# A change to a kernel

A Trainium2 kernel in Tile. Each change is traced through the code before it is run; then its result is given, and at the end why.

## The inputs

From the reference program:

~~~python
D_MODEL = 1024
BATCH = 1
SEQ = 2048
DEPTH = 1
DEC_BATCH = 1
DEC_SEQ = 256
PAST_LEN = 128
HEAD_DIM = 64
M_HEADS = 8
M_WIDTH = M_HEADS * HEAD_DIM
A_HEADS = 8
A_KV_HEADS = 2
A_WIDTH = A_HEADS * HEAD_DIM
KV_WIDTH = A_KV_HEADS * HEAD_DIM
MIX_WIDTH = M_WIDTH + A_WIDTH
N_GATES = 4 * M_HEADS
IN_COLS = 4 * M_WIDTH + N_GATES + A_WIDTH + 2 * KV_WIDTH
D_FF = 2816
CONV_W = 3
GRID_W = 64
CHUNK = 64
Q_BLOCK = 128
ROPE_THETA = 10000.0
EPS = 1e-6
kernel_name = "hybrid_mlstm_gqa_convffn_encoder"
_drawn_inputs = setup_inputs
def setup_inputs(seed: int = 0) -> dict:
    key = jax.random.key(seed)
    ks = jax.random.split(key, 20)
    nrm = jax.random.normal
    f32 = jnp.float32
    forget_bias = jnp.tile(jnp.linspace(3.0, 6.0, M_HEADS, dtype=f32), 2)
    b_gates = jnp.concatenate([
        0.1 * nrm(ks[0], (DEPTH, 2 * M_HEADS), f32),
        forget_bias[None] + 0.1 * nrm(ks[1], (DEPTH, 2 * M_HEADS), f32),
    ], axis=-1)
    conv_center = jnp.array([0.0, 1.0, 0.0], f32).reshape(1, 3, 1)
    return {
        "x_prompt": nrm(ks[2], (BATCH, SEQ, D_MODEL), f32),
        "x_sample": nrm(ks[3], (DEC_BATCH, DEC_SEQ, D_MODEL), f32),
        "w_in": nrm(ks[4], (DEPTH, D_MODEL, IN_COLS), f32) * D_MODEL ** -0.5,
        "b_gates": b_gates,
        "mh_norm_w": 1.0 + 0.05 * nrm(ks[5], (DEPTH, M_WIDTH), f32),
        "q_norm_w": 1.0 + 0.05 * nrm(ks[6], (DEPTH, HEAD_DIM), f32),
        "k_norm_w": 1.0 + 0.05 * nrm(ks[7], (DEPTH, HEAD_DIM), f32),
        "w_out": nrm(ks[8], (DEPTH, MIX_WIDTH, D_MODEL), f32) * MIX_WIDTH ** -0.5,
        "norm1_w": 1.0 + 0.05 * nrm(ks[9], (DEPTH, D_MODEL), f32),
        "norm2_w": 1.0 + 0.05 * nrm(ks[10], (DEPTH, D_MODEL), f32),
        "w_up": nrm(ks[11], (DEPTH, D_MODEL, 2 * D_FF), f32) * D_MODEL ** -0.5,
        "conv_w": conv_center + 0.3 * nrm(ks[12], (DEPTH, CONV_W, 2 * D_FF), f32),
        "conv_b": 0.01 * nrm(ks[13], (DEPTH, 2 * D_FF), f32),
        "w_down": nrm(ks[14], (DEPTH, D_FF, D_MODEL), f32) * D_FF ** -0.5,
        "final_norm_w": 1.0 + 0.05 * nrm(ks[15], (D_MODEL,), f32),
    }
def setup_inputs(seed=0):
    import zlib
    import numpy as np
    out = dict(_drawn_inputs(seed))
    spreads = {}
    factors = {'q_norm_w': 8.0, 'k_norm_w': 8.0, 'conv_b': 7.639, 'mh_norm_w': 3.215}
    for name, (base, spread) in spreads.items():
        noise = np.random.default_rng([zlib.crc32(name.encode()), seed]).standard_normal(out[name].shape)
        drawn = base * np.exp(spread * noise) if base else spread * noise
        out[name] = __import__('jax').numpy.asarray(drawn.astype(out[name].dtype))
    for name, factor in factors.items():
        out[name] = (out[name] * factor).astype(out[name].dtype)
    return out
~~~

## The kernel

This version passes the check below. Parts that the changes do not touch are left out, as marked.

~~~python
from contextlib import ExitStack
import numpy as np
import concourse.bass as bass
import concourse.tile as tile
from concourse import mybir
from concourse.masks import make_identity
F32 = mybir.dt.float32
F32R = mybir.dt.float32r
AF = mybir.ActivationFunctionType
ALU = mybir.AluOpType
AX = mybir.AxisListType
PSUM = bass.MemoryType.PSUM
DRAM = bass.MemoryType.DRAM
P = 128
D = 1024
NCC = D // P
T1, T2 = 2048, 256
T = T1 + T2
NT = T // P
NT1 = T1 // P
HD = 64
FF = 2816
NFC = FF // P
EPS = 1e-6
NEG = -1e30
ACOL = 2048
MPRI = 2000
STORE = "sync"
SCB = 2
MB = 2
MJ = 1
BLK = 768
BT = 256
NB = T // BT
NTB = 8
CX = 6
WU = {1: 2, 2: 4}
NX0 = 2
NPC = 1
WSTEP = 2
MXE = 2
LASTP = 3
OW3 = 3
OTB = 3
MXB = 8
LAGO = 2
AB = 3
NH = 386
NW = 2 * NH + 1
DT = (0, 2 * NH, 2 * NH + BLK, T)
APRI = 1000
WB = 8
RST = 512
QZB = 1
S1B = 2
DMB = 3
KWB = 2
CSTEPS = 52
ORDER = (0, 1, 2, 3, 4, 5, 8, 6, 7)
TDVE = 6
LEAD = 1.3
WD = 4
YB = 4
UB = 6
RW = 4
PO = 4
PB = 4
PEB = 2
XB = 4
PLAG = 3
ZT = 3
SG = 3
RS = 2
TP = 4
V, G = "vector", "gpsimd"
P1 = ((V, V),) * 7
LOP = ()
DLAG = 6
SEGS = ((0, NT1), (NT1, NT))
def f32(ap):
    return ap.bitcast(F32)
class Ctx:
    pass
def rstd_of(g, pool, ms, n, name):
    nc = g.nc
    r = pool.tile([P, n], F32, tag="rstd", name=name)
    nc.gpsimd.tensor_scalar(r, ms, EPS, None, ALU.add)
    nc.gpsimd.tensor_tensor(r, r, g.mhalf[:, 0:n], ALU.pow)
    return r
def split(g, hi, lo, src, r, col=None):
    nc = g.nc
    nc.sync.dma_start(r, src)
    nc.scalar.activation(hi, r, AF.Copy, scale=1.0 if col is None else col)
    if col is None:
        nc.vector.tensor_tensor(lo, r, f32(hi), ALU.subtract)
    else:
        nc.vector.scalar_tensor_tensor(lo, r, col, f32(hi), ALU.mult, ALU.subtract)
def load_split(g, hi, lo, src, pool, name, step, col=None, bufs=2):
    n = src.shape[-1]
    for k in range(0, n, step):
        r = pool.tile([P, step], F32, tag="raw", name=f"{name}_{k}", bufs=bufs)
        split(g, hi[:, k:k + step], lo[:, k:k + step], src[:, k:k + step], r, col)
def rstd_bc(g, sp, pp, sqs, n, ptag, name, bufs=1, act=False):
    nc = g.nc
    k = n // P
    ps = pp.tile([P, 512], F32, tag=ptag, name="rs_" + name, bufs=bufs)
    for t in range(k):
        for i, sq in enumerate(sqs):
            nc.tensor.matmul(ps[:, 504 + 2 * t:506 + 2 * t], sq[:, t * P:(t + 1) * P], g.ones, start=i == 0,
                             stop=i == len(sqs) - 1)
    r = sp.tile([P, 4], F32, tag="rcol", name="rcol_" + name)[:, 0:k]
    if act:
        sr = sp.tile([P, 4], F32, tag="rcol0", name="rcol0_" + name, bufs=1)[:, 0:k]
        nc.scalar.activation(sr, ps[:, 504:504 + 2 * k].rearrange("p (t o) -> p t o", o=2)[:, :, 0], AF.Sqrt, bias=g.eps)
    nc.vector.tensor_scalar(r, ps[:, 504:504 + 2 * k].rearrange("p (t o) -> p t o", o=2)[:, :, 0], EPS, None, ALU.add)
    if act:
        v, r = r, sr
        u = sp.tile([P, 4], F32, tag="rcol1", name="rcol1_" + name, bufs=1)[:, 0:k]
        nc.vector.reciprocal(r, r)
        nc.vector.scalar_tensor_tensor(u, r, -0.5, r, ALU.mult, ALU.mult)
        nc.vector.tensor_tensor(u, u, v, ALU.mult)
        nc.vector.scalar_tensor_tensor(r, u, 1.5, r, ALU.add, ALU.mult)
    else:
        nc.gpsimd.tensor_tensor(r, r, g.mhalf[:, 0:k], ALU.pow)
    for t in range(k):
        nc.tensor.matmul(ps[:, t * P:(t + 1) * P], r[:, t:t + 1].to_broadcast([P, P]), g.ident, start=True, stop=True)
    return ps[:, 0:n]
def phase_a(g, tc, sw, st_x, after_x, after_mm, after_pj):
    nc = g.nc
    with ExitStack() as st:
        sp = st.enter_context(tc.tile_pool(name="a_s", bufs=2, reuse_waits="tile"))
        cp = st.enter_context(tc.tile_pool(name="a_c", bufs=1, reuse_waits="tile"))
        pp = st.enter_context(tc.tile_pool(name="a_p", bufs=2, space=PSUM, reuse_waits="tile"))
        st_f = st.enter_context(ExitStack())
        wp = st_f.enter_context(tc.tile_pool(name="a_w", bufs=1, reuse_waits="tile"))
        sf = st_f.enter_context(tc.tile_pool(name="a_f", bufs=2, reuse_waits="tile"))
        st_j = st.enter_context(ExitStack())
        pj_ = st_j.enter_context(tc.tile_pool(name="a_j", bufs=2, space=PSUM, reuse_waits="tile"))
        sx = st_x.enter_context(tc.tile_pool(name="a_x", bufs=2, side="right", reuse_waits="tile"))
        pp.tile([P, 2, P], F32R, tag="pk", name="place_pk")
        pj_.tile([P, 1024], F32, tag="pj", name="place_pj", bufs=3)
        qkw = cp.tile([P, 2, HD], F32, name="qkw")
        rot = cp.tile([P, 2, HD], F32, name="rot")
        tab = cp.tile([P, NT1, 2, 2, HD], F32, name="tab")
        bgb = cp.tile([P, 32], F32, name="bgb")
        gps = [cp.tile([P, 2, 64], F32, name=f"gp{k}") for k in range(3)]
        ws = [wp.tile([P, 2, 800], F32R, name=f"w_a{c}") for c in range(NCC)]
        nTs, ms1 = {}, {}
        order = list(range(NT1, NT)) + list(range(NT1))
        first = [sw.tile([P, D], F32, tag="w", name=f"first{k}", bufs=WB) for k in range(8)]
        xw = [first[k].rearrange("p (c t) -> p c t", c=NCC) for k in range(NX0)]
        def front(i):
            b, o = i // 2, i % 2
            nT = nTs[i] = sf.tile([P, NCC, 2, P], F32R, tag="nT", name=f"n1T{i}", bufs=3)
            n = order.index(i)
            x = xw[n] if n < NX0 else sx.tile([P, NCC, P], F32, tag="x", name=f"x{i}", bufs=3)
            nc.sync.dma_start(x, g.xA[i])
            nc.scalar.activation(nT[:, :, 0, :], x, AF.Copy)
            nc.vector.tensor_tensor(nT[:, :, 1, :], x, f32(nT[:, :, 0, :]), ALU.subtract)
        def norm(i):
            b, o = i // 2, i % 2
            xr = sx.tile([P, D], F32, tag="xr", name=f"xr{i}", bufs=2)
            nc.sync.dma_start(xr, g.xR[i])
            g.st.dma_start(g.n1_d[b, :, :, o], f32(nTs[i]))
            z = sp.tile([P, 2], F32, tag="ms1", name=f"ms1_{i}", bufs=4)
            nc.scalar.activation(xr, xr, AF.Square, scale=1.0 / 32.0, accum_out=z[:, 0:1])
            nc.gpsimd.tensor_scalar(z[:, 0:1], z[:, 0:1], EPS, None, ALU.add)
            nc.gpsimd.tensor_scalar(z[:, 1:2], z[:, 0:1], EPS, None, ALU.mult)
            nc.gpsimd.tensor_tensor(g.rt[:, i:i + 1], z[:, 0:1], g.mhalf[:, 0:1], ALU.pow)
            ms1[i] = z
        def weights(cs):
            for c in cs:
                r = first[NX0 + c] if NX0 + c < 8 else sx.tile([P, D], F32, tag="x", name=f"ra{c}", bufs=3)
                split(g, ws[c][:, 0, :], ws[c][:, 1, :], g.w_a[c], r[:, 0:800], g.n1w[:, c:c + 1])
# ... lines 175 to 189 left out
        def tables2(n):
            eng = nc.vector if n.start < TDVE else nc.gpsimd
            for a in (1, 0):
                for r, t in enumerate((qkw, rot)):
                    eng.tensor_tensor(tab[:, n, a, r, :], tab[:, n, 0, r, :],
                                            t[:, a:a + 1, :].to_broadcast([P, n.stop - n.start, HD]), ALU.mult)
        def mm(*tiles):
            pjs = [pj_.tile([P, 1024], F32, tag="pj", name=f"pj{i}", bufs=3) for i in tiles]
# ... lines 198 to 209 left out
        def post1(i, pj):
            ri = g.rt[:, i:i + 1]
            u = pj[:, 0:640].rearrange("p (h d) -> p h d", d=HD)
            xh = sp.tile([P, 10, HD], F32, tag="xh", name=f"xh{i}", bufs=1)
            nc.scalar.activation(xh, u, AF.Square, scale=0.125)
            v = sp.tile([P, 2, 2, HD], F32R, tag="v", name=f"v{i}", bufs=2)
# ... lines 216 to 220 left out
            ms = sp.tile([P, 10], F32, tag="ms10", name=f"ms10_{i}")
            nc.vector.tensor_reduce(ms, xh, AX.X, ALU.add)
            r = sp.tile([P, 10], F32, tag="rstd", name=f"rqk{i}")
# ... lines 224 to 228 left out
            t1 = sp.tile([P, 10, HD], F32, tag="t1", name=f"t1_{i}")
            t2 = sp.tile([P, 10, HD], F32, tag="t2", name=f"t2_{i}", bufs=1)
# ... lines 231 to 235 left out
                    def half(t, z):
                        return t.rearrange("p h (r z f) -> p h r z f", r=2, z=2)[:, :, :, z, :]
# ... lines 238 to 242 left out
            qz = sp.tile([P, 8, P], F32R, tag="qz", name=f"qz{i}", bufs=2)
# ... lines 244 to 246 left out
            kz = sp.tile([P, 2, P], F32R, tag="kz", name=f"kz{i}", bufs=1)
# ... lines 248 to 250 left out
        def gates(i0, n):
            f = g.gtm[:, i0:i0 + n, 1, :]
            t4 = sp.tile([P, 4, 4, 16], F32, tag="t4", name=f"t4_{i0}", bufs=1)
# ... lines 254 to 264 left out
            for i in range(i0, i0 + n):
# ... lines 266 to 268 left out
                pg = pp.tile([40, 2, P], F32, tag="pk", name=f"pg{i}")
# ... lines 270 to 276 left out
        def post2(i, kz):
            pk = pp.tile([P, 2, P], F32R, tag="pk", name=f"pk{i}")
            kT = sp.tile([P, 2, P], F32R, tag="kT", name=f"kT{i}")
            for a in range(2):
                nc.tensor.transpose(pk[:, a, :], kz[:, a, :], g.identr)
            nc.scalar.activation(kT, f32(pk), AF.Copy)
            nc.scalar.dma_start(g.k_d[:, :, i * P:(i + 1) * P].rearrange("g p t -> p g t"), f32(kT))
# ... lines 284 to 320 left out
def gate_math(g, tc):
# ... lines 322 to 330 left out
    with ExitStack() as st:
        sp = st.enter_context(tc.tile_pool(name="g_s", bufs=1, side="right", reuse_waits="tile"))
        pp = st.enter_context(tc.tile_pool(name="g_p", bufs=1, space=PSUM, side="right", reuse_waits="tile"))
        def tmt(name):
            return sp.tile([P, NT, 2, 8], F32, name=name)
        def select(name, pattern, base, cm):
            t = sp.tile([P, P], F32, name=name)
            nc.gpsimd.memset(t, 1.0)
            nc.gpsimd.affine_select(out=t, in_=t, compare_op=ALU.is_ge, fill=0.0, base=base, pattern=pattern,
                                    channel_multiplier=cm)
            return t
# ... lines 342 to 344 left out
        lfc = sp.tile([P, 2, NT, 8], F32, name="lfc")
        nc.gpsimd.tensor_copy(lfc.rearrange("p b n h -> p n b h"), gt[:, :, 1])
        pb = pp.tile([P, 2, NT, 8], F32, tag="pb", name="pb")
# ... lines 348 to 356 left out
        mt = sp.tile([P, 2, NT, 8], F32, name="mt")
        for i0 in range(0, NT, 6):
            pt = pp.tile([P, 6, 64], F32, tag="pt", name=f"gpt{i0}")
# ... lines 360 to 363 left out
        nm = sp.tile([P, 2, NT, 8], F32, name="nm")
        nc.vector.tensor_tensor(nm, b.rearrange("p n b h -> p b n h"), mt, ALU.subtract)
        pe = []
        for d in range(2):
            pe.append(pp.tile([P, 2, NT, 8], F32, tag="pb" if d else "pt", name=f"pe{d}"))
# ... lines 369 to 372 left out
        mp, nml = sp.tile([P, 2, NT, 8], F32, name="mp"), sp.tile([P, 2, NT, 8], F32, name="nml")
# ... lines 374 to 379 left out
        def tok(k):
            return g.tm[:, :, k].rearrange("p n b h -> p b n h")
# ... lines 382 to 385 left out
        nc.scalar.activation(tok(3), mt, AF.Exp, scale=-1.0)
# ... lines 387 to 393 left out
        nmp = sp.tile([P, NT, 17], F32, name="nmp")
# ... lines 395 to 397 left out
        for i0 in range(0, NT, 4):
            n = min(4, NT - i0)
            pt = pp.tile([17, 4, P], F32, tag="pt", name=f"gnt{i0}")
            for i in range(i0, i0 + n):
                nc.tensor.transpose(pt[:, i - i0, :], nmp[:, i], g.ident)
            st_ = sp.tile([17, 4, P], F32, tag="nst", name=f"nst{i0}", bufs=2)
            nc.scalar.activation(st_[:, 0:n], pt[:, 0:n], AF.Copy)
            g.st.dma_start(g.nm_d[i0:i0 + n].rearrange("n r l -> r n l"), st_[:, 0:n])
def attention(g, tc, s1, s2, pp):
    nc = g.nc
    sp = s1
# ... lines 409 to 415 left out
    def load_kv(grp, k0, k1, after=None):
# ... lines 417 to 419 left out
        sp = s2 if n == NT1 else s1
        kv[(grp, k0)] = parts = []
        for t0 in range(0, n, 4):
            m = min(4, n - t0)
            s = f"{n}_{t0}"
            kk = sp.tile([P, m * P], F32R, tag="kk" + s, name=f"kk{grp}_{s}", bufs=1)
            kl1 = sp.tile([65, m * P], F32R, tag="kl1" + s, name=f"kl1{grp}_{s}", bufs=1)
            vv = sp.tile([P, m, P], F32R, tag="vv" + s, name=f"vv{grp}_{s}", bufs=1)
            vl = sp.tile([P, m, HD], F32R, tag="vl" + s, name=f"vl{grp}_{s}", bufs=1)
# ... lines 429 to 442 left out
    def part(s):
        t, r = 0, []
        for q in s.qs:
            r.append((t, q))
            t += q[2] - q[1]
        return r
    qzs = {}
    def load_q(n):
        if n in qzs or n >= len(hbs):
            return
        t = 0
        qz = qzs[n] = sp.tile([P, 4, P], F32R, tag="qz", name=f"bq{n}", bufs=QZB)
        for h, q0, q1 in hbs[n][1]:
            nc.sync.dma_start(f32(qz[:, t:t + q1 - q0]), g.q_d[h, q0:q1].rearrange("n p d -> p n d"))
            t += q1 - q0
    def prep(n):
# ... lines 459 to 469 left out
        pq = pp.tile([P, 1024], F32R, tag="sc", name="pq" + s.nm)
# ... lines 471 to 473 left out
        s.qq = sp.tile([P, 512], F32R, tag="qq", name="qq" + s.nm, bufs=2)
        nc.scalar.activation(s.qq[:, 0:s.N], f32(pq[:, 0:s.N]), AF.Copy)
        s.qm = sp.tile([65, 512], F32R, tag="qm", name="qm" + s.nm, bufs=2)
        nc.scalar.activation(s.qm[0:HD, 0:s.N], f32(pq[0:HD, 0:s.N]), AF.Copy)
        s.mx = sp.tile([P, 4, 2], F32, tag="mx", name="mx" + s.nm, bufs=2)
# ... lines 479 to 482 left out
    def maxstep(s):
        t0, z0 = s.todo.pop(0)
        ps = pp.tile([P, 1024], F32, tag="sc", name=f"px{s.nm}_{t0}_{z0}")
# ... lines 486 to 497 left out
    def prep2(s):
        nq = s.nq
        s.m4 = sp.tile([P, 4], F32, tag="m4", name="m4" + s.nm, bufs=2)
        nc.vector.tensor_reduce(s.m4[:, 0:nq], s.mx[:, 0:nq, 0:s.nsp], AX.X, ALU.max)
        m4r = sp.tile([P, 4], F32R, tag="m4r", name="m4r" + s.nm, bufs=2)
        nc.vector.tensor_scalar(m4r[:, 0:nq], s.m4[:, 0:nq], -1.0, None, ALU.mult)
        pr = pp.tile([P, 1024], F32, tag="sc", name="pr" + s.nm)
        for t in range(nq):
            nc.tensor.matmul(pr[:, t * P:(t + 1) * P], m4r[:, t:t + 1].to_broadcast([P, P]), g.identr, start=True,
                             stop=True)
        nc.scalar.activation(s.qm[HD:HD + 1, 0:s.N], pr[HD:HD + 1, 0:s.N], AF.Copy)
    def scores(s, kp):
        kk, kl1 = s.kv[kp // 2][0:2]
        ps = pp.tile([P, 1024], F32, tag="sc", name=f"ps{s.nm}_{kp}")
# ... lines 512 to 516 left out
        pe = sp.tile([P, 1024], F32, tag="pe", name=f"pe{s.nm}_{kp}", bufs=PEB)
        x = sp.tile([P, 2, 1024], F32R, tag="px", name=f"xx{s.nm}_{kp}", bufs=XB)
# ... lines 519 to 522 left out
    def values(s, kp, x):
        if kp == 0:
            s.pv = pp.tile([P, 512], F32, tag="pv", name="pv" + s.nm, bufs=1)
        vv, vl = s.kv[kp // 2][2:4]
        for z in range(2):
            kt = 2 * kp + z
            x1, x2 = (x[:, a, z * 512:(z + 1) * 512] for a in range(2))
            nc.tensor.matmul(s.pv, vv[:, kt % 4, :], x1, start=kt == 0, stop=False)
            nc.tensor.matmul(s.pv[0:HD], vl[:, kt % 4, :], x1, start=False, stop=False)
            nc.tensor.matmul(s.pv, vv[:, kt % 4, :], x2, start=False, stop=kt == s.nk - 1)
    def fin1(s):
        s.o1 = sp.tile([P, 256], F32, tag="o1", name="o1" + s.nm, bufs=1)
        if s.n == len(hbs) - 3:
            g.hold = s.o1
        s.rs = sp.tile([P, 256], F32, tag="rs", name="rs" + s.nm, bufs=1)
        for z in range(2):
            for r, o in ((0, s.o1), (HD, s.rs)):
                nc.scalar.activation(o[HD * z:HD * z + HD], s.pv[r:r + HD, 256 * z:256 * z + 256], AF.Copy)
# ... lines 541 to 563 left out
    def drain():
        b, kp, x = pend.pop(0)
        values(b, kp, x)
        if kp == b.nk // 2 - 1:
            fin1(b)
            fins.append(b)
# ... lines 570 to 574 left out
        for kp in range(nkp):
# ... lines 576 to 597 left out
def mlstm(g, tc, s1, sp, sw, sn, pj_, pm):
    nc = g.nc
    mhw = s1.tile([P, 4], F32, tag="mhw", name="mhw", bufs=1)
# ... lines 601 to 605 left out
    def weights(p):
        s = Pair()
        s.p = p
        s.hs = slice(2 * p, 2 * p + 2)
        s.w = [sw.tile([P, 2, 512], F32R, tag="w", name=f"wm{p}_{c}", bufs=WB) for c in range(NCC)]
        for c in range(NCC):
            load_split(g, s.w[c][:, 0, :], s.w[c][:, 1, :], g.w_m[p, c], g.raw, f"rm{p}_{c}", RST,
                       g.n1w[:, c:c + 1])
        s.kT, s.qb, s.va, s.C, s.kw = [], [], [], [], {}
        for i in range(NT):
            s.C.append(sp.tile([P, 2, 65], F32, tag="C", name=f"C{p}_{i}", bufs=NT))
        for b in range(NB):
            s.kT.append(s1.tile([P, BT], F32, tag="kT", name=f"mkT{p}_{b}", bufs=NB))
            s.qb.append(s1.tile([P, 2, 2, P], F32, tag="qb", name=f"qb{p}_{b}", bufs=NB))
            s.va.append(s1.tile([P, 2, 2, 65], F32, tag="va", name=f"va{p}_{b}", bufs=NB))
        return s
    def steps():
        for c in range(NCC):
            for o in range(2):
                for k, ah in enumerate(((0, 0), (0, 1), (1, 0))):
                    yield c, o, k, ah
    def proj(s, b):
        nm = f"{s.p}_{b}"
        nT = [sn.tile([P, 2, 2, P], F32R, tag="nT", name=f"mn{nm}_{c}", bufs=NTB) for c in range(NCC)]
        for c in range(NCC):
            nc.sync.dma_start(f32(nT[c]), g.n1_d[b, :, c])
        pj = pj_.tile([P, 2, BT], F32, tag="mj", name="mj" + nm, bufs=MJ)
# ... lines 633 to 640 left out
        og = s1.tile([P, 2, P], F32, tag="og", name="og" + nm, bufs=1)
        pv = pj_.tile([P, 2, BT], F32, tag="mj", name="mv" + nm, bufs=MJ)
# ... lines 643 to 652 left out
    def proj_halves(s, b, w0, name):
        nm = f"{s.p}_{b}"
        nT = [sn.tile([P, 2, 2, P], F32R, tag="nT", name=f"{name}n{nm}_{c}", bufs=NTB) for c in range(NCC)]
        for c in range(NCC):
            nc.sync.dma_start(f32(nT[c]), g.n1_d[b, :, c])
        pj = pj_.tile([P, 2, BT], F32, tag="mj", name=name + nm, bufs=MJ)
        for c, o, k, (a, h) in steps():
            nc.tensor.matmul(pj[:, o].rearrange("p (n t) -> p n t", t=P), s.w[c][:, a, w0 + o * P:w0 + (o + 1) * P], nT[c][:, :, h, :],
                             start=(c + o + k == 0), stop=(c == NCC - 1 and k == 2 and o == 1))
        return pj
    def proj_kv(s, b):
        pj = proj_halves(s, b, 0, "mj")
        nc.scalar.activation(s.kT[b], pj[:, 0], AF.Copy)
        s.vT = s1.tile([P, BT], F32, tag="og", name=f"vT{s.p}_{b}", bufs=1)
        nc.scalar.activation(s.vT, pj[:, 1], AF.Copy)
    def vback(s, b):
        pt = pm.tile([P, 2, P], F32, tag="m", name=f"mvt{s.p}_{b}")
        for o in range(2):
            nc.tensor.transpose(pt[:, o], s.vT[:, o * P:(o + 1) * P], g.ident)
        for o in range(2):
            nc.scalar.activation(s.va[b][:, o, :, 0:64], pt[:, o].rearrange("p (h d) -> p h d", h=2), AF.Copy,
                                 scale=g.rt[:, 2 * b + o:2 * b + o + 1])
        nc.gpsimd.memset(s.va[b][:, :, :, 64:65], 1.0)
    def proj_qo(s, b):
# ... lines 677 to 681 left out
        og = s.og[b] = s1.tile([P, BT], F32, tag="ogT", name=f"ogT{s.p}_{b}", bufs=OTB)
        rb = s1.tile([P, 2, P], F32, tag="og", name=f"rb{b}", bufs=1)
        nc.sync.dma_start(rb, g.nm_d[2 * b:2 * b + 2, 16].unsqueeze(0).to_broadcast([P, 2, P]))
        nc.vector.tensor_tensor(og, pj[:, 1], rb.rearrange("p n t -> p (n t)"), ALU.mult)
        nc.scalar.activation(og, og, AF.Tanh, scale=0.5)
        w = mhw[:, s.p:s.p + 1]
        nc.vector.tensor_scalar(og, og, w, w, ALU.mult, ALU.add)
    def projT(s, b):
        nm = f"{s.p}_{b}"
        pt = pm.tile([P, 2, P], F32, tag="m", name="mt" + nm)
        for o in range(2):
            nc.tensor.transpose(pt[:, o], s.kT[b][:, o * P:(o + 1) * P], g.ident)
        kt = s1.tile([P, 2, P], F32, tag="kt", name="mkt" + nm, bufs=1)
        nc.scalar.activation(kt, pt, AF.Copy)
        for o in range(2):
            i = 2 * b + o
            kw = s.kw[i] = s1.tile([P, 2, 2, 64], F32, tag="kw", name=f"kw{s.p}_{i}", bufs=KWB)
# ... lines 699 to 701 left out
    def upd(s, i):
        nm = f"{s.p}_{i}"
        kw = s.kw.pop(i)
        pu = pm.tile([P, 2, 130], F32, tag="m", name="mu" + nm)
# ... lines 706 to 714 left out
    def recur(s):
        for (c0, c1) in SEGS:
            for k in range(c1 - c0 - 1):
                for d in range(2):
                    c = c0 + k if d == 0 else c1 - 1 - k
                    nx = c + 1 if d == 0 else c - 1
                    nc.vector.scalar_tensor_tensor(s.C[nx][:, d, :], s.C[c][:, d, :], g.dec[:, s.p, d, c:c + 1],
                                                   s.C[nx][:, d, :], ALU.mult, ALU.add)
    def out_a(s, i):
        nm = f"{s.p}_{i}"
        o = Pair()
        o.dm = sp.tile([P, 2, 2, P], F32, tag="dm", name="dm" + nm, bufs=DMB)
# ... lines 727 to 735 left out
        if s.p < LASTP:
            if i % 2 == 0:
                s.og = s1.tile([P, 2, P], F32, tag="ogT", name="ogr" + nm, bufs=OTB)
# ... lines 739 to 741 left out
    def out_b(s, i, o):
        nm = f"{s.p}_{i}"
        pS = pm.tile([P, 2, P], F32, tag="m", name="mS" + nm)
# ... lines 745 to 750 left out
        pI = pm.tile([P, 2, 2, 65], F32, tag="m", name="mI" + nm)
# ... lines 752 to 754 left out
        o.s1 = sp.tile([P, 2, 2, 65], F32, tag="s1", name="s1" + nm, bufs=S1B)
        nc.vector.tensor_tensor(o.s1, pI.rearrange("p h d e -> p d h e"),
                                tm[:, i, 2, :, s.hs].unsqueeze(3).to_broadcast([P, 2, 2, 65]), ALU.mult)
    def out_c(s, i, o):
        nm = f"{s.p}_{i}"
        s1 = o.s1
        pN = pm.tile([P, 2, 2, 65], F32, tag="m", name="mN" + nm)
# ... lines 762 to 765 left out
        dn = sp.tile([P, 2, 2], F32, tag="dn", name="dn" + nm, bufs=4)
# ... lines 767 to 771 left out
        hh = o.hh = sp.tile([P, 2, 64], F32, tag="hh", name="hh" + nm, bufs=DLAG)
        nc.vector.tensor_tensor(hh, s1[:, 0, :, 0:64], s1[:, 1, :, 0:64], ALU.add)
        ms = sp.tile([P, 2], F32, tag="mms", name="mms" + nm, bufs=4)
# ... lines 775 to 780 left out
    def out_d(s, b, os2):
        nm = f"{s.p}_{b}"
        pT = pm.tile([P, 2, P], F32, tag="m", name="mT" + nm)
        for k, o in enumerate(os2):
            nc.tensor.transpose(pT[:, k], o.hh.rearrange("p h d -> p (h d)"), g.ident)
        mx = sp.tile([P, 2, P], F32, tag="mmx", name="mmx" + nm, bufs=1)
        if s.p < LASTP:
            nc.scalar.activation(mx, pT, AF.Copy, scale=mhw[:, s.p:s.p + 1])
        else:
            nc.vector.tensor_tensor(mx.rearrange("p n t -> p (n t)"), pT.rearrange("p n t -> p (n t)"), s.og[b], ALU.mult)
        (nc.scalar if s.p < LASTP else nc.sync).dma_start(g.mix_d[b, :, s.p], mx.rearrange("p n t -> p (n t)"))
# ... lines 792 to 843 left out
def phase_c(g, sn, sp, pp, wps):
# ... lines 845 to 847 left out
    def weights(c):
        wo.append([wps[c // 4].tile([P, 2, 512], F32R, tag="w", name=f"wo{c}_{k}", bufs=WB) for k in range(2)])
        for k, w in enumerate(wo[c]):
            t = g.raw.tile([P, 512], F32, tag="raw", name=f"ro{c}_{k}", bufs=2)
            split(g, w[:, 0, :], w[:, 1, :], g.w_out[0, c * P:c * P + P, 512 * k:512 * k + 512], t)
    def mix(b, c):
        if ORDER.index(b) % 2:
            m = sp.tile([P, 2, BT], F32R, tag="mx", name=f"cmx{b}_{c}", bufs=MXB)
        else:
            m = sn.tile([P, 2, BT], F32R, tag="nT", name=f"cmx{b}_{c}", bufs=NTB)
        if (b, c) == (ORDER[6], 0):
            nc.gpsimd.tensor_copy(m[0:1, 1, 0:1], g.hold[0:1, 0:1])
        nc.sync.dma_start(f32(m[:, 1]), g.mix_d[b, :, c])
        nc.scalar.activation(m[:, 0], f32(m[:, 1]), AF.Copy)
        nc.vector.tensor_tensor(m[:, 1], f32(m[:, 1]), f32(m[:, 0]), ALU.subtract)
        return m
    def loads(b):
        return [mix(b, c) for c in range(NCC - 1)]
    def loads2(b, mx):
        mx.append(mix(b, NCC - 1))
        i = ORDER.index(b)
        if i == NB - 1:
            x = [f32(sp.tile([P, 2, BT], F32R, tag="mx", name=f"cx{b}_{z}", bufs=MXB)) for z in range(4)]
        else:
            x = [sp.tile([P, 2, BT], F32, tag="x", name=f"cx{b}_{z}", bufs=CX) for z in range(2 if i == NB - 3 else 4)]
            x += [g.raw.tile([P, 512], F32, tag="raw", name=f"cx{b}_{z}", bufs=2).rearrange("p (o t) -> p o t", o=2)
                  for z in range(len(x), 4)]
        for z in range(4):
            nc.sync.dma_start(x[z], g.xT[b, :, 2 * z:2 * z + 2])
        return x
    def mm(b, zs, mx):
        pos = [pp.tile([P, 2, BT], F32, tag="po", name=f"po{b}_{z}") for z in zs]
        for cs in ((range(NCC),) if len(zs) == 1 else (range(NCC - 1), (NCC - 1,))):
            for po, z in zip(pos, zs):
                for o in range(2):
                    n = slice(((2 * z + o) % 4) * P, ((2 * z + o) % 4 + 1) * P)
                    for c in cs:
                        for k, (a, h) in enumerate(((0, 0), (0, 1), (1, 0))):
                            nc.tensor.matmul(po[:, o], wo[c][z // 2][:, a, n], mx[c][:, h, :],
                                             start=c + o + k == 0, stop=c == NCC - 1 and o == 1 and k == 2)
                    if o == 0 and len(zs) == 1:
                        yield None
        return pos
    def post(b, z, x, po, acc):
        nc.vector.tensor_tensor(x[z], po, x[z], ALU.add)
        g.st.dma_start(g.x1_d[b, :, 2 * z:2 * z + 2], x[z])
        q = acc if z == 0 else sp.tile([P, 2, BT], F32, tag="sq", name=f"csq{b}_{z}", bufs=1)
        nc.scalar.activation(q, x[z], AF.Square, scale=1.0 / 32.0)
        if z == 3 and b == ORDER[-1]:
            g.last_sq = q
        elif z:
            nc.vector.tensor_tensor(acc, acc, q, ALU.add)
    def tail(b, x, acc):
        if b == ORDER[-1]:
            sqs = [acc[:, 0], acc[:, 1], g.last_sq[:, 0], g.last_sq[:, 1]]
        else:
            nc.vector.tensor_tensor(acc[:, 0], acc[:, 0], acc[:, 1], ALU.add)
            sqs = [acc[:, 0]]
        r = rstd_bc(g, sp, pp, sqs, BT, "r", f"c{b}", act=b == ORDER[-1])
        for z in range(4):
            for o in range(2):
                nc.vector.scalar_tensor_tensor(x[z][:, o], x[z][:, o], g.n2w[:, 2 * z + o:2 * z + o + 1],
                                               r, ALU.mult, ALU.mult)
            (nc.gpsimd if b == ORDER[-1] else g.st).dma_start(g.n2_d[:, 2 * z:2 * z + 2, b * BT:(b + 1) * BT], x[z])
        g.normed.add(b)
# ... lines 913 to 918 left out
    for i, b in enumerate(ORDER):
        yield 2 * b
        mx = pre.pop(b) if b in pre else loads(b)
        x = loads2(b, mx)
        if i + 1 < NB and i + 1 != 6 and 2 * ORDER[i + 1] in g.mixed5:
            pre[ORDER[i + 1]] = loads(ORDER[i + 1])
        for zs in ((0, 1), (2,), (3,)) if i == NB - 2 else ((0,), (1,), (2,), (3,)):
            pos = yield from mm(b, zs, mx)
            if zs[0] == 0:
                if prev is not None:
                    tail(*prev)
                acc = sp.tile([P, 2, BT], F32, tag="acc", name=f"cacc{b}", bufs=1)
            for z, po in zip(zs, pos):
                post(b, z, x, po, acc)
            if zs[-1] < 3:
                yield None
        prev = (b, x, acc)
    g.c_end = lambda: tail(*prev)
OPS = ("11", "21", "t2", "t1", "t3", "22", "t4")
EARLY, MID, LATE = OPS[:3], OPS[3:4], OPS[4:]
ND = T // BLK
NG = NFC // 2
SMB = 4
ACB = 2
SQB = 4
WSD = ("t2", "t1", "t3", "22")
DOPS = ("11", "21", "22", "t1", "t3", "t2", "t4")
def n2_ops(pool, b, which):
    return {k: pool.tile([P, NCC // 2, 2, NH], F32R, tag="n" + k, name=f"n{k}_{b}", bufs=1) for k in which}
# ... lines 948 to 961 left out
SUMS = {"t1": (0, 0), "t3": (0, 1), "t4": (1, 0), "t2": (1, 1)}
def n2_sums(g, pool, b, c, engs=("vector",) * 4):
    nc = g.nc
    n = (DT[b + 1] - DT[b]) // 2
    rs = []
    for k in range(2):
        r = pool.tile([P, D], F32, tag="raw", name=f"rn{b}_{c}_{k}", bufs=RW)[:, 0:2 * n].rearrange("p (h t) -> p h t", h=2)
        nc.sync.dma_start(r, g.n2_d[:, c + NCC // 2 * k, DT[b]:DT[b + 1]].rearrange("p (h t) -> p h t", h=2))
        rs.append(r)
    (b11, b12), (b21, b22) = ((r[:, 0], r[:, 1]) for r in rs)
    for eng, (o, p, q) in zip(engs, ((b11, b12, b11), (b12, b22, b12), (b22, b22, b11), (b21, b21, b22))):
        getattr(nc, eng).tensor_tensor(o, p, q, ALU.subtract)
    for k in range(2):
        g.st.dma_start(g.n2t_d[b, k, :, c, :, 0:n], rs[k])
def w_sums(g, sa, a11, a12, a21, a22, dst, nm):
    nc = g.nc
    h = D // 2
    x, y = (sa.tile([P, D], F32, tag="sum", name=f"tw{k}_{nm}", bufs=SMB) for k in range(2))
    t2, t1, t3, t4 = x[:, 0:h], x[:, h:D], y[:, 0:h], y[:, h:D]
    for o, p, q, op in ((t1, a21, a22, ALU.add), (t2, t1, a11, ALU.subtract),
                        (t3, a11, a21, ALU.subtract), (t4, a12, t2, ALU.subtract)):
        nc.vector.tensor_tensor(o, p, q, op)
    for k, t in enumerate((x, y)):
        g.st.dma_start(dst[:, 2 * k:2 * k + 2], t.rearrange("p (k n) -> p k n", k=2))
    return x, y
def split_w(g, pool, src, nm):
    nc = g.nc
    m = src.shape[-1] // (D // 2)
    w = pool.tile([P, m, 2, NCC // 2, P], F32R, tag=f"w{m}", name="w" + nm, bufs=WU[m])
    hi, lo = (w[:, :, a].rearrange("p m c n -> p m (c n)") for a in range(2))
    src = src.rearrange("p (m n) -> p m n", m=m)
    nc.scalar.activation(hi, src, AF.Copy)
    nc.vector.tensor_tensor(lo, src, f32(hi), ALU.subtract)
    return [w[:, i] for i in range(m)]
class UpPair:
    def __init__(s, g, s1, ps, b, jj):
        s.g, s.nc, s.s1, s.ps, s.pc, s.b, s.jj = g, g.nc, s1, ps, ps, b, jj
        s.n = (DT[b + 1] - DT[b]) // 2
        s.nm = f"{b}_{jj}"
        r1 = s.raw(1)
        s.nc.sync.dma_start(r1, g.w_up[jj].rearrange("p c n -> p (c n)"))
        s.r1 = r1
        s.w = dict(zip(("11", "21"), split_w(g, s1, r1, "a" + s.nm)))
        s.p1 = s.bank("a")
    def raw(s, k, n=D):
        return s.s1.tile([P, D], F32, tag="raw", name=f"ru{k}_{s.nm}", bufs=RW)[:, 0:n]
    def bank(s, k):
        return (s.pc if k == "c" else s.ps).tile([P, 512], F32, tag="p", name=f"p{k}_{s.nm}", bufs=PB)[:, 0:s.n]
    def mul(s, p, k, ops, add=False):
        w = s.w.pop(k)
        for c in range(NCC // 2):
            for i, (aa, bb) in enumerate(((0, 0), (0, 1), (1, 0))):
                s.nc.tensor.matmul(p, w[:, aa, c, :], ops[k][:, c, bb, 0:s.n], start=c == 0 and i == 0 and not add,
                                   stop=c == NCC // 2 - 1 and i == 2, skip_group_check=add)
    def copy(s, o, p):
        s.nc.scalar.activation(o, p, AF.Copy)
    def add(s, o, p, q):
        s.nc.vector.tensor_tensor(o, p, q, ALU.add)
    def sums(s, sa):
        g, h, nc = s.g, D // 2, s.nc
        dst = g.wsu_d[s.jj // 2]
        if s.b:
            s.x, s.y = (sa.tile([P, D], F32, tag="sum", name=f"rs{k}_{s.nm}", bufs=SMB) for k in range(2))
# ... lines 1025 to 1059 left out
    def second(s, ops):
        s.p2 = s.bank("b")
        s.mul(s.p2, "21", ops)
def n2_block(g, sl, b):
    ops = {}
    for k, e in zip(OPS, P1):
        ops.update(n2_ops(sl[k], b, [k]))
        n2_load(g, ops, b, k, engs=e)
    return ops
def phase_d(g, tc, s1, sm, sw, pd, ops, first):
    nc = g.nc
    with ExitStack() as st:
        sr = st.enter_context(tc.tile_pool(name="d_l", bufs=1, side="right", reuse_waits="tile"))
        sl = {k: s1 if k in EARLY else sm if k in MID else sr for k in OPS}
        pp = st.enter_context(tc.tile_pool(name="d_p", bufs=2, space=PSUM, reuse_waits="tile"))
        with g.su as su:
            up_phase(g, tc, su, s1, sw, sl, (pd, pp), ops, first)
        down_phase(g, tc, st, s1, sl, (pp, pd))
def up_phase(g, tc, st, s1, sw, sl, banks, ops, first):
    nc = g.nc
    sa = st.enter_context(tc.tile_pool(name="d_a", bufs=1, reuse_waits="tile"))
    sp = st.enter_context(tc.tile_pool(name="d_s", bufs=2, reuse_waits="tile"))
# ... lines 1082 to 1087 left out
    cw = sa.tile([P, 4, 2 * NFC], F32, name="cw")
    nc.sync.dma_start(cw, g.conv)
    NC = NW - BLK
    carry = sa.tile([P, 2 * NFC, NC], F32, name="carry")
    H = BLK // 2
    def begin(b, gi):
        if (b, gi) == (0, 0):
            return first
        prs = [UpPair(g, s1, banks[k], b, 2 * gi + NFC * (1 - k)) for k in range(2)]
        for p in prs:
            p.mul(p.p1, "11", opsb[b])
        for p in prs:
            p.second(opsb[b])
        return prs
    def rest(b, gi, prs):
        if (b, gi) != (0, 0):
            for p in prs:
                p.sums(sw)
        o = NC if b else 1
        nn = DT[b + 1] - DT[b]
        us = [[sp.tile([P, NW], F32, tag="u", name=f"u{b}_{p.jj + k}", bufs=UB) for k in range(2)] for p in prs]
        for k in range(6):
            for p, u in zip(prs, us):
                p.step(k, opsb[b], sa, *(x[:, o:o + nn] for x in u))
        return us
    def conv(b, jj, u, y):
        if b:
            nc.scalar.activation(u[:, 0:NC], carry[:, jj, :], AF.Copy)
        if b < ND - 1:
            nc.scalar.activation(carry[:, jj, :], u[:, BLK:NW], AF.Copy)
        nc.scalar.activation(y, u[:, 1:1 + BLK], AF.Identity, scale=cw[:, 1, jj:jj + 1], bias=cw[:, 3, jj:jj + 1])
        cut = T1 - b * BLK
        if cut < BLK:
            yc = sp.tile([P, 2], F32, tag="yc", name=f"yc{b}_{jj}", bufs=2)
# ... lines 1122 to 1125 left out
        if cut < BLK:
            for t, k in ((cut - 1, 0), (cut, 2)):
                nc.scalar.activation(y[:, t:t + 1], u[:, t + k:t + k + 1], AF.Identity,
                                     scale=cw[:, k, jj:jj + 1], bias=yc[:, t - cut + 1:t - cut + 2])
    def gate(b, gi, us):
        yg, ya = (sa.tile([P, 2, 2, H], F32, tag="y", name=f"y{k}{b}_{gi}", bufs=YB) for k in "ga")
        for y, u, jj in ((yg, us[0], 2 * gi + NFC), (ya, us[1], 2 * gi)):
            for k in range(2):
                conv(b, jj + k, u[k], y[:, k].rearrange("p z n -> p (z n)"))
# ... lines 1135 to 1137 left out
        for k, src in (("11", ya[:, 0, 0]), ("21", ya[:, 1, 0]), ("22", ya[:, 1, 1])):
            g.st.dma_start(g.act_d[b, DOPS.index(k), :, gi], src)
        ts = sa.tile([P, 4, H], F32, tag="ts", name=f"ts{b}_{gi}", bufs=1)
        nc.vector.tensor_tensor(ts[:, 0:2], ya[:, :, 1], ya[:, 0], ALU.subtract)
        nc.vector.tensor_tensor(ts[:, 2], ya[:, 1, 1], ts[:, 0], ALU.subtract)
        nc.vector.tensor_tensor(ts[:, 3], ya[:, 1, 0], ts[:, 2], ALU.subtract)
        g.st.dma_start(g.act_d[b, 3:7, :, gi].rearrange("k p n -> p k n"), ts)
    opsb = {0: ops}
    seq = [(b, gi) for b in range(ND) for gi in range(NG)]
    prs = begin(0, 0)
    for i, (b, gi) in enumerate(seq):
        if b < ND - 1 and SG <= gi < SG + NCC // 2:
            n2_sums(g, s1, b + 1, gi - SG)
        k = (gi - 1) // 2 + (0 if b == 1 else NG // 2)
        if b and gi % 2 and k < NG or (b, gi) == (2, NG - 1):
            k = NG - 1 if gi == NG - 1 else k
            r = [s1.tile([P, D], F32, tag="raw", name=f"rd{k}_{z}", bufs=RW) for z in range(2)]
            for z in range(2):
                nc.sync.dma_start(r[z], g.w_down[0, (2 * k + z) * P:(2 * k + z + 1) * P, :])
            h = D // 2
            w_sums(g, sw, r[0][:, 0:h], r[1][:, 0:h], r[0][:, h:D], r[1][:, h:D],
                   g.wsd_d[:, :, k].rearrange("k p n -> p k n"), f"d{k}")
        us = rest(b, gi, prs)
        if i + 1 < len(seq):
            nb, ng = seq[i + 1]
            if nb not in opsb:
                opsb[nb] = n2_block(g, sl, nb)
            prs = begin(nb, ng)
        gate(b, gi, us)
def down_phase(g, tc, st, s1, sl, banks):
    nc = g.nc
    sp = st.enter_context(tc.tile_pool(name="e_s", bufs=2, reuse_waits="tile"))
    KB = BLK // BT
    H = BLK // 2
    hd = D // 2
    Z = (slice(0, H), slice(H, BLK))
    turn = [0]
    def act_tile(b, k, g0, g1):
        key = OPS[turn[0] % len(OPS)]
        t = n2_ops(sl[key], ND + turn[0], [key])[key]
        turn[0] += 1
        src = g.act_d[b, DOPS.index(k)]
        for z in range(0, g1 - g0, 2):
            m = min(2, g1 - g0 - z)
            hi, lo = (t[:, z:z + m, a, 0:H] for a in range(2))
            nc.sync.dma_start(f32(lo), src[:, g0 + z:g0 + z + m])
            nc.scalar.activation(hi, f32(lo), AF.Copy)
            nc.vector.tensor_tensor(lo, f32(lo), f32(hi), ALU.subtract)
        return t
    def wts(b, k, g0, g1):
        r = s1.tile([P, 2, hd], F32, tag="raw", name=f"re{b}_{k}_{g0}", bufs=RW)[:, 0:g1 - g0]
        if k in WSD:
            nc.sync.dma_start(r, g.wsd_d[WSD.index(k), :, g0:g1])
        else:
            c0, j0 = {"11": (0, 0), "21": (0, 1), "t4": (hd, 1)}[k]
            src = g.w_down[0].rearrange("(q two p) n -> two p q n", two=2, p=P)
            nc.sync.dma_start(r, src[j0, :, g0:g1, c0:c0 + hd])
        return split_w(g, s1 if g1 - g0 == 2 else sp, r.rearrange("p m n -> p (m n)"), f"e{b}_{k}_{g0}")
    def square(accs, b, c, z, sms, end):
        a = accs[c][:, Z[z]]
        first = not sms
        q = sp.tile([P, H], F32, tag=f"sm{z}" if first else "sq", name=f"sq{b}_{c}_{z}", bufs=1 if first else SQB)
        nc.scalar.activation(q, a, AF.Square, scale=1.0 / 32.0)
        if first or end and c == NCC - 1:
            sms.append(q)
        else:
            (nc.vector if end else nc.gpsimd).tensor_tensor(sms[0], sms[0], q, ALU.add)
        if not end:
            nc.scalar.activation(a, a, AF.Copy, scale=g.fw[:, c:c + 1])
    def finish(accs, b, z, sms, bank):
        r = rstd_bc(g, sp, bank, sms, H, "p", f"d{b}_{z}", bufs=4)
        def out(c):
            a = accs[c][:, Z[z]]
            if (b, z) == (ND - 1, 0) and c >= HALF:
                nc.vector.scalar_tensor_tensor(a, a, g.fw[:, c:c + 1], r, ALU.mult, ALU.mult)
            else:
                nc.vector.tensor_tensor(a, a, r, ALU.mult)
            g.st.dma_start(g.yT[c, :, b * BLK + z * H:b * BLK + (z + 1) * H], a)
        for c in range(NCC):
            out(c)
    HALF = NCC // 2
    for b in range(ND):
        accs = []
        for c in range(NCC):
            a = sp.tile([P, KB, BT], F32, tag=f"acc{c}", name=f"acc{b}_{c}", bufs=ACB)
# ... lines 1223 to 1226 left out
        def newbanks(pool, nm):
            return [pool.tile([P, 512], F32, tag="p", name=f"p{nm}{b}_{c}", bufs=4)[:, 0:H] for c in range(HALF)]
        def add(ps, c0, z, fin):
            for c in range(HALF):
                a = accs[c0 + c][:, Z[z]]
                nc.vector.tensor_tensor(a, ps[c], a, ALU.add)
                if fin:
                    square(accs, b, c0 + c, z, sms[z], b == ND - 1 and c0 == HALF and z == 0)
        def mul(ps, k, more):
            for g0, g1 in ((0, 4), (4, 8), (8, NG)):
                t = act_tile(b, k, g0, g1)
                ws = [(z, wts(b, k, z, min(z + 2, g1))) for z in range(g0, g1, 2)]
                steps = [(z + i, w[i], c) for z, w in ws for i in range(len(w)) for c in range(HALF)]
                if (b, k, g1) == (ND - 1, "t4", NG):
                    steps.sort(key=lambda v: v[2])
                for gi, w, c in steps:
                    for m, (aa, bb) in enumerate(((0, 0), (0, 1), (1, 0))):
                        nc.tensor.matmul(ps[c], w[:, aa, c, :], t[:, gi - g0, bb, 0:H],
                                         start=gi == 0 and m == 0 and not more,
                                         stop=gi == NG - 1 and m == 2, skip_group_check=more)
# ... lines 1247 to 1265 left out
def body(tc, aps, phases="abcd"):
# ... lines 1267 to 1269 left out
    g.st = getattr(nc, STORE)
    g.__dict__.update(aps)
    with ExitStack() as st:
        dp = st.enter_context(tc.tile_pool(name="dram", bufs=1, space=DRAM))
        kp = st.enter_context(tc.tile_pool(name="konst", bufs=1))
        def pool(stack, name, **kw):
            return stack.enter_context(tc.tile_pool(name=name, reuse_waits="tile", **kw))
        def dram(name, shape):
            setattr(g, name, dp.tile(shape, F32, name=name))
        dram("n1_d", [NB, P, NCC, 2, 2, P])
        dram("n2_d", [P, NCC, T])
        dram("n2t_d", [len(DT) - 1, 2, P, NCC // 2, 2, NH])
        dram("mix_d", [NB, P, NCC, BT])
        dram("x1_d", [NB, P, NCC, BT])
        dram("wsu_d", [NFC, P, 4, D // 2])
        dram("wsd_d", [4, P, NG, D // 2])
        dram("act_d", [ND, 7, P, NG, BLK // 2])
        dram("q_d", [8, NT, P, P])
        dram("k_d", [2, P, T])
        dram("v_d", [2, P, NT, 2, HD])
        dram("nm_d", [NT, 17, P])
        dram("og_d", [4, NB, P, 2, P])
        g.ident = kp.tile([P, P], F32, name="ident")
        make_identity(nc, g.ident)
        g.identr = kp.tile([P, P], F32R, name="identr")
        nc.vector.tensor_copy(g.identr, g.ident)
        g.mhalf = kp.tile([P, 16], F32, name="mhalf")
        nc.gpsimd.memset(g.mhalf, -0.5)
        g.eps = kp.tile([P, 1], F32, name="eps")
        nc.gpsimd.memset(g.eps, EPS)
        g.ones = kp.tile([P, 2], F32, name="ones")
        nc.gpsimd.memset(g.ones, 1.0)
        nw = kp.tile([P, 3, NCC], F32, name="nw")
        nc.sync.dma_start(nw, g.norms)
        g.n1w, g.n2w, g.fw = (nw[:, k] for k in range(3))
        s_wo = st.enter_context(ExitStack())
        with ExitStack() as s2:
            ab = pool(s2, "ab", bufs=1)
            g.tm = ab.tile([P, NT, 4, 2, 8], F32, name="tm")
            g.rt = ab.tile([P, NT], F32, name="rt")
            g.rh = ab.tile([P, NT], F32, name="rh")
            g.dec = ab.tile([P, 4, 2, NT], F32, name="dec")
            sw = pool(s_wo, "m_w", bufs=1, side="right")
            g.raw = pool(s_wo, "m_r", bufs=2, side="right")
            s_m = s2.enter_context(ExitStack())
            with ExitStack() as s3:
                rp = pool(s3, "rowp", bufs=1)
                g.rows = rp.tile([40, 2, T], F32, name="rows")
                g.lnr = rp.tile([P, NT], F32, name="lnr")
                g.gtm = rp.tile([P, NT, 2, 16], F32, name="gtm")
                def after_x():
                    g.sn = pool(s_wo, "m_n", bufs=1, side="right")
                def after_mm():
                    g.sm = pool(s_m, "m_s", bufs=2, side="right")
                def after_pj():
                    g.pj = pool(s_m, "m_j", bufs=MJ, space=PSUM, side="right")
# ... lines 1326 to 1332 left out
            def after_m():
                s_m.close()
                sc = pool(s_wo, "c_s", bufs=2, side="right")
                pc = pool(s_wo, "c_p", bufs=2, space=PSUM, side="right")
                g.s_sw = s_wo.enter_context(ExitStack())
                swo = pool(g.s_sw, "wo", bufs=1, side="right")
                return phase_c(g, g.sn, sc, pc, (sw, swo))
# ... lines 1340 to 1404 left out
def rope_table():
    row = np.repeat(np.arange(T1 // 64, dtype=np.float32), 64)
    col = np.tile(np.arange(64, dtype=np.float32), T1 // 64)
    inv = (np.float32(10000.0) ** (-np.arange(16, dtype=np.float32) / np.float32(16))).astype(np.float32)
    ar, ac = row[:, None] * inv, col[:, None] * inv
    ang = np.concatenate([ar, ar, ac, ac], axis=-1)
    sgn = np.repeat(np.array([-1, 1, -1, 1], np.float32), 16)
    return np.ascontiguousarray(np.stack([np.cos(ang), np.sin(ang) * sgn], axis=1).astype(np.float32))
_OUTS = [("yT", (NCC, P, T))]
# ... lines 1414 to 1416 left out
    def col(v):
        return v.reshape(-1, P).T
# ... lines 1419 to 1435 left out
def kernel(**inputs):
# ... lines 1437 to 1441 left out
    for n, a in arrays.items():
        aps[n] = nc.dram_tensor(n, a.shape, mybir.dt.from_np(a.dtype), kind="ExternalInput").ap()
    for n, s in _OUTS:
        aps[n] = nc.dram_tensor(n, s, F32, kind="ExternalOutput").ap()
# ... lines 1446 to 1451 left out
~~~

## The check

Each version is built for the chip and then run in the instruction-level simulator with its race detector on. The run must end, and the outputs must be finite and agree with the reference within bounds. A version can fail by a data race, a semaphore race, a deadlock, NaN or inf, wrong values, a read of memory that it has not written, or a refusal by the build. The simulator fills memory that was never written with NaN and refuses most reads of bytes that still belong to an earlier tile. Tile gives a tile its slot at its first write; tiles of one tag take their slots in the order in which the code first writes them, while other ready work may be reordered; a deadlock over slots is found when the kernel is built.

## Change 1, to the kernel above

~~~diff
--- before.py
+++ after.py
@@ -70,6 +70,7 @@
 PLAG = 3
 ZT = 3
 SG = 3
+LS = (7, 8, 9, 10)
 RS = 2
 TP = 4
 V, G = "vector", "gpsimd"
@@ -100,31 +101,33 @@
     for k in range(0, n, step):
         r = pool.tile([P, step], F32, tag="raw", name=f"{name}_{k}", bufs=bufs)
         split(g, hi[:, k:k + step], lo[:, k:k + step], src[:, k:k + step], r, col)
-def rstd_bc(g, sp, pp, sqs, n, ptag, name, bufs=1, act=False):
-    nc = g.nc
-    k = n // P
+def square_sums(g, pp, sqs, k, ptag, name, bufs=1):
     ps = pp.tile([P, 512], F32, tag=ptag, name="rs_" + name, bufs=bufs)
     for t in range(k):
         for i, sq in enumerate(sqs):
-            nc.tensor.matmul(ps[:, 504 + 2 * t:506 + 2 * t], sq[:, t * P:(t + 1) * P], g.ones, start=i == 0,
-                             stop=i == len(sqs) - 1)
+            g.nc.tensor.matmul(ps[:, 504 + 2 * t:506 + 2 * t], sq[:, t * P:(t + 1) * P], g.ones, start=i == 0,
+                               stop=i == len(sqs) - 1)
+    return ps, ps[:, 504:504 + 2 * k].rearrange("p (t o) -> p t o", o=2)[:, :, 0]
+def rstd_bc(g, sp, pp, sqs, n, ptag, name, bufs=1):
+    nc = g.nc
+    k = n // P
+    ps, q = square_sums(g, pp, sqs, k, ptag, name, bufs)
     r = sp.tile([P, 4], F32, tag="rcol", name="rcol_" + name)[:, 0:k]
-    if act:
-        sr = sp.tile([P, 4], F32, tag="rcol0", name="rcol0_" + name, bufs=1)[:, 0:k]
-        nc.scalar.activation(sr, ps[:, 504:504 + 2 * k].rearrange("p (t o) -> p t o", o=2)[:, :, 0], AF.Sqrt, bias=g.eps)
-    nc.vector.tensor_scalar(r, ps[:, 504:504 + 2 * k].rearrange("p (t o) -> p t o", o=2)[:, :, 0], EPS, None, ALU.add)
-    if act:
-        v, r = r, sr
-        u = sp.tile([P, 4], F32, tag="rcol1", name="rcol1_" + name, bufs=1)[:, 0:k]
-        nc.vector.reciprocal(r, r)
-        nc.vector.scalar_tensor_tensor(u, r, -0.5, r, ALU.mult, ALU.mult)
-        nc.vector.tensor_tensor(u, u, v, ALU.mult)
-        nc.vector.scalar_tensor_tensor(r, u, 1.5, r, ALU.add, ALU.mult)
-    else:
-        nc.gpsimd.tensor_tensor(r, r, g.mhalf[:, 0:k], ALU.pow)
+    nc.vector.tensor_scalar(r, q, EPS, None, ALU.add)
+    nc.gpsimd.tensor_tensor(r, r, g.mhalf[:, 0:k], ALU.pow)
     for t in range(k):
         nc.tensor.matmul(ps[:, t * P:(t + 1) * P], r[:, t:t + 1].to_broadcast([P, P]), g.ident, start=True, stop=True)
     return ps[:, 0:n]
+def late_scale(g, s1, b, z):
+    nc = g.nc
+    t = s1.tile([P, D], F32, tag="raw", name=f"nl{b}_{z}", bufs=RW)
+    x, r = t[:, 0:2 * BT].rearrange("p (o n) -> p o n", o=2), t[:, 2 * BT:3 * BT]
+    nc.gpsimd.dma_start(x, g.x1_d[b, :, 2 * z:2 * z + 2])
+    nc.gpsimd.dma_start(r.rearrange("p (t q) -> p t q", q=P), g.rl_d[:].unsqueeze(0).to_broadcast([P, BT // P, P]))
+    for o in range(2):
+        nc.scalar.activation(x[:, o], x[:, o], AF.Copy, scale=g.n2w[:, 2 * z + o:2 * z + o + 1])
+        nc.gpsimd.tensor_tensor(x[:, o], x[:, o], r, ALU.mult)
+    nc.gpsimd.dma_start(g.n2_d[:, 2 * z:2 * z + 2, b * BT:(b + 1) * BT], x)
 def phase_a(g, tc, sw, st_x, after_x, after_mm, after_pj):
     nc = g.nc
     with ExitStack() as st:
@@ -899,16 +902,18 @@
             nc.vector.tensor_tensor(acc, acc, q, ALU.add)
     def tail(b, x, acc):
         if b == ORDER[-1]:
-            sqs = [acc[:, 0], acc[:, 1], g.last_sq[:, 0], g.last_sq[:, 1]]
-        else:
-            nc.vector.tensor_tensor(acc[:, 0], acc[:, 0], acc[:, 1], ALU.add)
-            sqs = [acc[:, 0]]
-        r = rstd_bc(g, sp, pp, sqs, BT, "r", f"c{b}", act=b == ORDER[-1])
+            _, q = square_sums(g, pp, [acc[:, 0], acc[:, 1], g.last_sq[:, 0], g.last_sq[:, 1]], BT // P, "r", f"c{b}")
+            nc.scalar.activation(g.rcol, q, AF.Identity, bias=g.eps)
+            nc.gpsimd.tensor_tensor(g.rcol, g.rcol, g.mhalf[:, 0:BT // P], ALU.pow)
+            nc.gpsimd.dma_start(g.rl_d.rearrange("t p -> p t"), g.rcol)
+            return
+        nc.vector.tensor_tensor(acc[:, 0], acc[:, 0], acc[:, 1], ALU.add)
+        r = rstd_bc(g, sp, pp, [acc[:, 0]], BT, "r", f"c{b}")
         for z in range(4):
             for o in range(2):
                 nc.vector.scalar_tensor_tensor(x[z][:, o], x[z][:, o], g.n2w[:, 2 * z + o:2 * z + o + 1],
                                                r, ALU.mult, ALU.mult)
-            (nc.gpsimd if b == ORDER[-1] else g.st).dma_start(g.n2_d[:, 2 * z:2 * z + 2, b * BT:(b + 1) * BT], x[z])
+            g.st.dma_start(g.n2_d[:, 2 * z:2 * z + 2, b * BT:(b + 1) * BT], x[z])
         g.normed.add(b)
     for c in range(NCC):
         weights(c)
@@ -1148,6 +1153,8 @@
     for i, (b, gi) in enumerate(seq):
         if b < ND - 1 and SG <= gi < SG + NCC // 2:
             n2_sums(g, s1, b + 1, gi - SG)
+        if b == 0 and gi in LS:
+            late_scale(g, s1, ORDER[-1], LS.index(gi))
         k = (gi - 1) // 2 + (0 if b == 1 else NG // 2)
         if b and gi % 2 and k < NG or (b, gi) == (2, NG - 1):
             k = NG - 1 if gi == NG - 1 else k
@@ -1288,6 +1295,7 @@
         dram("k_d", [2, P, T])
         dram("v_d", [2, P, NT, 2, HD])
         dram("nm_d", [NT, 17, P])
+        dram("rl_d", [BT // P, P])
         dram("og_d", [4, NB, P, 2, P])
         g.ident = kp.tile([P, P], F32, name="ident")
         make_identity(nc, g.ident)
@@ -1297,6 +1305,7 @@
         nc.gpsimd.memset(g.mhalf, -0.5)
         g.eps = kp.tile([P, 1], F32, name="eps")
         nc.gpsimd.memset(g.eps, EPS)
+        g.rcol = kp.tile([P, BT // P], F32, name="rcol")
         g.ones = kp.tile([P, 2], F32, name="ones")
         nc.gpsimd.memset(g.ones, 1.0)
         nw = kp.tile([P, 3, NCC], F32, name="nw")
~~~

### Trace

1. The diff, hunk by hunk.
   - `LS = (7, 8, 9, 10)`: a new tuple of `gi` values.
   - `square_sums` is split out of `rstd_bc`: one PSUM tile of tag `ptag`, columns 504 to 507 for k=2. `rstd_bc` loses `act` and the tags `rcol0` and `rcol1`.
   - `late_scale` is new: one tile of tag "raw" in `s1`, reads of `x1_d` and `rl_d`, a write of `n2_d`.
   - `tail` for `ORDER[-1]`: sums, then `g.rcol`, then `g.rl_d`, then return. `n2_d` and `g.normed` are not touched there.
   - `up_phase` calls `late_scale` at b=0.
   - New `rl_d` [2,128] in DRAM and new `g.rcol` [128,2] in `konst`.

2. Does `square_sums` keep the arithmetic of `rstd_bc`? Slice, lhsT and flags are those removed. For t=0 four matmuls go to columns 504:506, `start` on the first and `stop` on the fourth; t=1 does the same at 506:508. The groups run one after the other, so the second group's start, which clears the bank's bits but not its data by the Trainium skill's PSUM page, harms no open group. For the ordinary blocks `q` is the old view, and `bufs` is passed through (4 in `finish`). Nothing else in the printed code passes `act`. Closed.

3. Which values reach `rl_d`? With `sq[:, t*P:(t+1)*P]` as the stationary operand, the output partition is the token within half t. View `q` takes columns 504 and 506, giving [128,2], the shape of `g.rcol`. ScalarE writes q + 1e-6 with `AF.Identity` and a [P,1] bias; it may read fp32 PSUM. GpSimd then raises it to `mhalf[:, 0:2]`, -0.5, in SBUF only. `mhalf` and `eps` are filled by memsets at the start. Columns 504 to 507 are all written before `q` reads two of them. The result is rstd, which the old branch got by a Newton step. Closed.

4. Does the store put each token where the load expects it? `g.rl_d.rearrange("t p -> p t")` receives `rcol[p,t]` at element t*128+p. The load broadcasts [2,128] over the partitions into `r.rearrange("p (t q) -> p t q", q=P)`, so r[:, t*128+q] is token t*128+q. Shapes [128,2,128] agree, and the same unsqueeze and broadcast form stands for `nm_d`. The store's last dim is strided in DRAM, so it lowers to one descriptor per element: 256 short ones, far below any limit named. The Trainium skill's DMA page calls this slow, not illegal. Whether the builder wants a permission for it does not show on the printed lines; a small risk remains.

5. Is the tile in `late_scale` in bounds? D=1024; x uses 0:512 as [2,256], r uses 512:768. Both are written by DMA before use, and 768:1024 is never read. For z=0 the channels are 0 and 1, for z=3 they are 6 and 7, with `n2w` columns 2z+o up to 7. `Copy` takes a column scale, GpSimd multiplies SBUF operands, and the DMAs do not cast. The result x*n2w*r matches the replaced expression.

6. Does `x1_d[7]` hold the unscaled sum? `post` adds `po` into x[z] and stores x[z] to `x1_d[b, :, 2*z:2*z+2]` for every z. The removed scaling came after that store. The late load therefore gets x1. It is a tracked DRAM tile, so Tile orders the load after the store's completion.

7. Could `n2_d` columns of block 7 be read before they are written? ORDER[-1] is 7, columns 1792:2048. DT is (0, 772, 1540, 2304). At b=0, `n2_sums` for block 1 reads 772:1540 at gi 3 to 6, and block 0 covers 0:772. The first printed read that includes 1792 is `n2_sums(g, s1, 2, ...)` at b=1, gi=3: c=0 reads channels 0 and 4. By then b=0 has gone through gi 7, 8, 9 and 10 (NG=11), with z=0 to 3, so all eight channels are written. Blocks 6 and 8, the other parts of 1540:2304, still go through the ordinary tail. `n2_load` is partly left out, but its call for block 2 comes only at the end of b=1. Closed.

8. Is `rl_d` written before gi=7 of b=0? `g.c_end = lambda: tail(*prev)` writes it. The line that calls `c_end` is left out, but the tail allocates in phase C pools under that closure, and its own reads of `acc` and `last_sq` belong there. The old version needed it before b=1, gi=3; a call in the loop between these is not printed in `up_phase`. This stays an assumption. `g.normed` now lacks 7; its readers are left out too, and the printed `pre` test uses `g.mixed5`.

9. Can the extra "raw" tile deadlock the four slots? At gi=7 the two pairs' `r1` tiles, allocated by `begin`, are still needed by `sums` in `rest`. `late_scale` takes a third slot, then `rest` takes more. The new tile's work needs only x1, rl and constants, and its final DMA frees it with no help from `rest`. At gi 3 to 6 `n2_sums` takes two such tiles in the same place, a heavier demand. No cycle.

10. Same-engine neighbours: in `late_scale` DMA, ScalarE scale, GpSimd multiply and DMA store touch the same tile bytes, as do activation, pow and store on `g.rcol`. Tile places the semaphores for each, a GpSimd-queue DMA included. `rcol` is written once, so no reuse arises.

11. Space: `konst` gains one tile of 8 bytes per partition before padding; `c_s` loses two small tags. The total cannot be formed from the printed lines. Growth is small.

12. Weighing: no printed line gives a failure. The riskiest access is the read of `rl_d` and the late `n2_d` write; the block bounds 1540:2304 at b=1, gi=3 against writes at b=0, gi 7 to 10 close the latter. Residual doubts are the strided DRAM store and the unseen place of `c_end`. The forecast is a pass.

Verdict before the run: it passes the check (chance of passing: 82 in 100).

### Result

The version passed the check.

## Why change 1 passed

A near version produced NaN or inf:

~~~text
NonfiniteError: n2_d_61 has 32768 nan elements, 33.50785340314136%
~~~

From that version to this one:

~~~diff
--- before.py
+++ after.py
@@ -71,5 +71,5 @@
 ZT = 3
 SG = 3
-LS = (8, 10, 12, 14)
+LS = (7, 8, 9, 10)
 RS = 2
 TP = 4
~~~

The riskiest point is whether block 7 of `n2_d` is complete before it is read. `tail` now returns early for `ORDER[-1]`, so only `late_scale` writes columns 1792:2048, two channels per call, under `if b == 0 and gi in LS`.

`gi` runs over `range(NG)` with `NG = NFC // 2` = 11, that is 0 to 10. `LS = (7, 8, 9, 10)` therefore fires four times, and z = 0 to 3 covers channels 0 to 7. The first printed read of those columns, `n2_sums(g, s1, b + 1, gi - SG)` at b=1, gi=3, comes later.

With `(8, 10, 12, 14)` the values 12 and 14 never occur. Only channels 0 to 3 of block 7 are written. At c=0, k=1 the read takes channel 4 over 1540:2304: 128 × 764 = 97,792 elements, of which 128 × 256 = 32,768 were never written, which is 33.508%, exactly the message's count and share. The deciding rule comes from the code's loop bounds, together with the check's statement that unwritten memory holds NaN. The message names `n2_d` but no instruction; its count and share fit the k=1 read at each of c=0 to 3 alike, and that c=0 is the one reported is likely, as it comes first.

The trace in hindsight. The forecast was right. Step 7 decided it: it set NG=11 against the four values of `LS`, counted all eight channels, and placed the first printed read at b=1, gi=3. Step 10 is loose in saying that `rcol` is written once, since the activation writes it and the in-place pow writes it again. Step 8 rested on the left-out call of `c_end`, and step 9 partly on the left-out lines of `sums` and `step`; step 7 passed over the left-out body of `n2_load` by the place of its call for block 2. The result settles for the build and simulator that the strided store to `rl_d` is accepted, that `rl_d` is written before its read, and that the extra "raw" tile causes no deadlock over slots. A run on a chip: not run.

To carry over. When a producer is moved into a loop and triggered by a list of indices, compare every index with the loop's range and count the slices written before the first read of the buffer.
